# A change to a kernel

A Trainium2 kernel in Tile. Each change is traced through the code before it is run; then its result is given, and at the end why.

## The inputs

From the reference program:

~~~python
D_MODEL = 1024
BATCH = 1
SEQ = 512
DEPTH = 2
N_MEM = 256
N_A_LAYERS = DEPTH // 2
N_B_LAYERS = DEPTH - N_A_LAYERS
QBLOCK = 128
TOK_HEADS = 12
HEAD_DIM = 64
MEM_HEADS = 4
MEM_HEAD_DIM = 64
TOK_WIDTH = TOK_HEADS * HEAD_DIM
MEM_WIDTH = MEM_HEADS * MEM_HEAD_DIM
MIX_WIDTH = TOK_WIDTH + MEM_WIDTH
MLA_Q_RANK = 256
MLA_KV_RANK = 128
MLA_NOPE = 64
MLA_ROPE = 32
MLA_V = HEAD_DIM
ROPE_THETA = 10000.0
MLA_IN = MLA_Q_RANK + MLA_KV_RANK + MLA_ROPE + MEM_WIDTH
NSA_GROUPS = 2
NSA_HPG = TOK_HEADS // NSA_GROUPS
NSA_BRANCHES = 3
CMP_LEN = 32
CMP_STRIDE = 16
CMP_HIDDEN = 256
SEL_LEN = 64
SEL_TOPK = 16
WINDOW = 512
NSA_IN = TOK_WIDTH + TOK_HEADS * NSA_BRANCHES + MEM_WIDTH
NSA_KV = NSA_BRANCHES * 2 * NSA_GROUPS * HEAD_DIM
D_FF = 2816
DN_ALPHA = (2 * DEPTH) ** 0.25
DN_BETA = (8 * DEPTH) ** -0.25
LN_EPS = 1e-5
RMS_EPS = 1e-6
NEG = -1e30
FORCE_BONUS = 1e4
kernel_name = "yoco_mla_nsa_macaron_deepnorm_mem"
_drawn_inputs = setup_inputs
def setup_inputs(seed: int = 0) -> dict:
    key = jax.random.key(seed)
    ks = jax.random.split(key, 20)
    def nrm(k, shape, fan_in, gain=1.0):
        return jax.random.normal(k, shape, jnp.float32) * (gain * fan_in ** -0.5)
    def gain(k, shape):
        return 1.0 + 0.02 * jax.random.normal(k, shape, jnp.float32)
    return {
        "x": jax.random.normal(ks[0], (BATCH, SEQ, D_MODEL), jnp.float32),
        "mem": jax.random.normal(ks[1], (BATCH, N_MEM, D_MODEL), jnp.float32),
        "ln_g": gain(ks[2], (DEPTH, 3, D_MODEL)),
        "ln_b": 0.02 * jax.random.normal(ks[3], (DEPTH, 3, D_MODEL), jnp.float32),
        "ffn_w_gu": nrm(ks[4], (DEPTH, 2, D_MODEL, 2 * D_FF), D_MODEL),
        "ffn_w_down": nrm(ks[5], (DEPTH, 2, D_FF, D_MODEL), D_FF, DN_BETA),
        "w_mem_kv": nrm(ks[6], (DEPTH, D_MODEL, 2 * MEM_WIDTH), D_MODEL),
        "w_out": nrm(ks[7], (DEPTH, MIX_WIDTH, D_MODEL), MIX_WIDTH, DN_BETA),
        "mla_w_in": nrm(ks[8], (N_A_LAYERS, D_MODEL, MLA_IN), D_MODEL),
        "mla_q_norm_g": gain(ks[9], (N_A_LAYERS, MLA_Q_RANK)),
        "mla_kv_norm_g": gain(ks[10], (N_A_LAYERS, MLA_KV_RANK)),
        "mla_w_uq": nrm(ks[11], (N_A_LAYERS, MLA_Q_RANK, TOK_HEADS * (MLA_NOPE + MLA_ROPE)), MLA_Q_RANK),
        "mla_w_ukv": nrm(ks[12], (N_A_LAYERS, MLA_KV_RANK, TOK_HEADS * (MLA_NOPE + MLA_V)), MLA_KV_RANK),
        "nsa_w_in": nrm(ks[13], (N_B_LAYERS, D_MODEL, NSA_IN), D_MODEL),
        "nsa_w_kv": nrm(ks[14], (D_MODEL, NSA_KV), D_MODEL),
        "cmp_pos": 0.1 * jax.random.normal(ks[15], (2, CMP_LEN, HEAD_DIM), jnp.float32),
        "cmp_w1": nrm(ks[16], (2, CMP_LEN * HEAD_DIM, CMP_HIDDEN), CMP_LEN * HEAD_DIM),
        "cmp_b1": 0.02 * jax.random.normal(ks[17], (2, CMP_HIDDEN), jnp.float32),
        "cmp_w2": nrm(ks[18], (2, CMP_HIDDEN, HEAD_DIM), CMP_HIDDEN),
    }
def setup_inputs(seed=0):
    import zlib
    import numpy as np
    out = dict(_drawn_inputs(seed))
    spreads = {}
    factors = {'mla_q_norm_g': 8.0,
     'mla_kv_norm_g': 8.0,
     'cmp_pos': 5.886,
     'cmp_b1': 28.247,
     'mem': 3.036,
     'w_mem_kv': 2.87}
    for name, (base, spread) in spreads.items():
        noise = np.random.default_rng([zlib.crc32(name.encode()), seed]).standard_normal(out[name].shape)
        drawn = base * np.exp(spread * noise) if base else spread * noise
        out[name] = __import__('jax').numpy.asarray(drawn.astype(out[name].dtype))
    for name, factor in factors.items():
        out[name] = (out[name] * factor).astype(out[name].dtype)
    return out
~~~

## The kernel

This version passes the check below. Parts that the changes do not touch are left out, as marked.

~~~python
import math
from contextlib import ExitStack
import numpy as np
import concourse.bass as bass
import concourse.tile as tile
from concourse import mybir
from concourse._compat import with_exitstack
F32 = mybir.dt.float32
F32R = mybir.dt.float32r
BF16 = mybir.dt.bfloat16
AF = mybir.ActivationFunctionType
ALU = mybir.AluOpType
AX = mybir.AxisListType
PSUM = bass.MemoryType.PSUM
P = 128
T = 512
D = 1024
NT = 4
NKT = 8
NFF = 22
HEADS = 12
NPAIR = 6
ALPHA = 4.0 ** 0.25
LN_EPS = 1e-5
RMS_EPS = 1e-6
NEG = -1e30
GROUPS = ((0, "sssds"), (5, "dsdsd"), (10, "sdsd"), (14, "sdsd"), (18, "sdsd"))
NKEY = 1024
MIXORDER = (6, 7, 0, 1, 2, 3, 4, 5)
P_OFF = (0, 128, 384, 768)
GELU_C = math.sqrt(2.0 / math.pi)
def _unit_order():
    order = []
    def ffn(l, f, s):
        for m0, items in GROUPS:
            m = m0
            for it in items:
                if it == "d":
                    order.extend((f"g{i}", (l, f, m), 1024, s) for i in range(4))
                else:
                    order.extend(("gu", (l, f, m, g), 1024, s) for g in range(2))
                m += 1
            for i in range(m0, m):
                order.append(("dn", (l, f, i), 1024, s))
    ffn(0, 0, 0)
    for l in range(2):
        for i in range(4):
            order.append(("wm", (l, i), 1024, 0))
    for i in range(4):
        order.append(("wc", (i,), 832, 0))
    for i in range(2):
        order.append(("wqm", (i,), 1024, 0))
    order.append(("wuv", (), 768, None))
    order.append(("wuk", (), 768, None))
    for i in range(3):
        order.append(("wuq", (i,), 1024, None))
    for k in MIXORDER:
        order.append(("wo", (0, k), 1024, 1))
    ffn(0, 1, 1)
    for i in range(4):
        order.append(("wkf", (i,), 1024, 1))
    for i in range(2):
        order.append(("wvv", (i,), 1024, 1))
    for j in range(2):
        for i in range(4):
            order.append(("w1", (j, i), 1024, 1))
        order.append(("w2", (j,), 256, 1))
    ffn(1, 0, 1)
    for i in range(3):
        order.append(("wgq", (i,), 876, 1))
    for i in range(6):
        order.append(("wq", (i,), 1024, 1))
    for k in MIXORDER:
        order.append(("wo", (1, k), 1024, 2))
    ffn(1, 1, 2)
    return order
@with_exitstack
def tile_trunk(ctx: ExitStack, tc, a: dict, out):
    nc = tc.nc
    order = _unit_order()
    const = ctx.enter_context(tc.tile_pool(name="const", bufs=1))
    wraw = ctx.enter_context(tc.tile_pool(name="wraw", bufs=4))
    wring = ctx.enter_context(tc.tile_pool(name="wring", bufs=3))
    x_dram = [tc.dram_tile([NT, P, D], F32, name=f"x_dram{l}") for l in range(2)]
    m_dram = [tc.dram_tile([P, 1024], F32, name=f"m_dram{l}") for l in range(2)]
    class W:
        pos = 0
        done = 0
        scope = None
        extra = None
        count = 0
        early = 0
        ready = {}
    def load(src, n=1024):
        raw = wraw.tile([P, 1024], F32, name="wraw")
        nc.sync.dma_start(raw[:, :n], src)
        return raw
    def combined(name, idx):
        l, f, m = idx
        lo, up = slice(0, 512), slice(512, 1024)
        op = nc.vector.tensor_tensor
        if name == "g0":
            W.g = load(a["gu"][l, f, m, 0])
            return W.g
        if name == "g1":
            W.u = load(a["gu"][l, f, m, 1])
            W.s = wraw.tile([P, 1024], F32, name="wraw")
            op(W.s[:, up], W.g[:, lo], W.u[:, lo], op=ALU.subtract)
            op(W.u[:, lo], W.u[:, lo], W.u[:, up], op=ALU.add)
            return W.u
        if name == "g2":
            op(W.s[:, lo], W.u[:, lo], W.g[:, lo], op=ALU.subtract)
            return W.s
        op(W.g[:, up], W.g[:, up], W.s[:, lo], op=ALU.subtract)
        return W.g[:, up]
    def prep():
        name, idx, n, scope = order[W.done]
        if name in ("g0", "g1", "g2", "g3"):
            raw = combined(name, idx)
            n = 512 if name == "g3" else n
        else:
            src = a[name]
            for i in idx:
                src = src[i]
            raw = load(src, n)
        pool, tag = wring, "r"
        if scope is not None and W.scope is not None:
            W.count += 1
            if W.count % 2:
                pool, tag = W.extra, "x"
        hi = pool.tile([P, 1024], F32R, tag=tag + "h", name="whi")
        lo = pool.tile([P, 1024], F32R, tag=tag + "l", name="wlo")
        nc.scalar.copy(hi[:, :n], raw[:, :n])
        eng = nc.gpsimd if W.scope is None else nc.vector
        eng.tensor_tensor(lo[:, :n], raw[:, :n], hi[:, :n].bitcast(F32), op=ALU.subtract)
        W.ready[W.done] = (hi, lo)
        W.done += 1
    def unit(name, idx, look):
        assert order[W.pos][:2] == (name, tuple(idx)), (order[W.pos], name, idx)
        if W.done <= W.pos:
            prep()
        ahead(look)
        W.pos += 1
        return W.ready.pop(W.pos - 1)
    def ahead(look):
        while W.done < len(order) and W.done <= W.pos + look:
            s = order[W.done][3]
            if s is not None and s != W.scope and not (W.scope is None and W.early < 3):
                break
            if s is not None and W.scope is None:
                W.early += 1
            prep()
    def split(hi, lo, src, scale=None, eng=None):
        eng = eng or nc.vector
        if scale is None:
            nc.scalar.copy(hi, src)
            eng.tensor_tensor(lo, src, hi.bitcast(F32), op=ALU.subtract)
        else:
            nc.scalar.mul(hi, src, scale)
            nc.vector.scalar_tensor_tensor(lo, src, scale, hi.bitcast(F32),
                                           op0=ALU.mult, op1=ALU.subtract)
    def zero(t):
        nc.vector.memset(t.bitcast(F32), 0.0)
    cst = const.tile([P, 400], F32, name="cst")
    nc.gpsimd.dma_start(cst, a["cst"])
    ident = cst[:, 0:128]
    valid = cst[:, 384:385]
    cbf = const.tile([P, 384], BF16, name="cbf")
    nc.vector.tensor_copy(cbf[:, 0:256], cst[:, 0:256])
    nc.vector.tensor_copy(cbf[:, 256:384], cst[:, 128:256])
    identb = cbf[:, 0:128]
    maskb = cbf[:, 128:256]
    maskb2 = cbf[:, 128:384]
    mhalf = cst[:, 385:387]
    class F:
        pass
    class PS:
        pass
    def psum_pool(side, name):
        old = getattr(PS, side + "_st", None)
        if old is not None:
            old.close()
        st = ExitStack()
        pool = st.enter_context(tc.tile_pool(name=f"{name}_{side}", bufs=1, space=PSUM, side=side,
                                             reuse_waits="tile"))
        setattr(PS, side, pool)
        setattr(PS, side + "_st", st)
    def bank(i):
        i %= 8
        return (PS.left if i < 5 else PS.right).tile([P, 512], F32, tag=f"b{i}", name="bank")
    def stile():
        return PS.left.tile([P, 512], F32, tag="s", name="s", bufs=3)
    def jtile():
        return PS.left.tile([P, 512], F32, tag="j", name="j", bufs=2)
    def s2tile():
        return PS.left.tile([P, 1024], F32, tag="s2", name="s2", bufs=2)
    def s1tile():
        return PS.left.tile([P, 512], F32, tag="s1", name="s1")
    def ttile():
        return PS.right.tile([P, 512], F32, tag="t", name="tb", bufs=2)
    def otile():
        return PS.right.tile([P, 512], F32, tag="o", name="o")
    def open_f(scope):
        F.st = ExitStack()
        F.xp = F.st.enter_context(tc.tile_pool(name=f"xp{scope}", bufs=1, reuse_waits="tile"))
        W.extra = F.st.enter_context(tc.tile_pool(name=f"wx{scope}", bufs=3, reuse_waits="tile"))
        F.sm = F.st.enter_context(tc.tile_pool(name=f"sm{scope}", bufs=2, reuse_waits="tile"))
        F.x = [F.xp.tile([P, D], F32, name=f"x{t}") for t in range(NT)]
        F.bk = 0
        W.scope = scope
        W.count = 0
    def close_f():
        F.st.close()
        W.scope = None
        W.extra = None
        W.early = 0
    def right_pool(name, bufs=1):
        st = ExitStack()
        pool = st.enter_context(tc.tile_pool(name=name, bufs=bufs, side="right", reuse_waits="tile"))
        return st, pool
    def load_gb(l, i):
        F.g = F.xp.tile([P, D], F32, tag="g", name="g")
        F.b = F.xp.tile([P, D], F32, tag="b", name="b")
        nc.gpsimd.dma_start(F.g, a["ln_g"][l, i:i + 1, :].to_broadcast([P, D]))
        nc.gpsimd.dma_start(F.b, a["ln_b"][l, i:i + 1, :].to_broadcast([P, D]))
    def new_xt():
        F.xhi = F.xp.tile([P, NKT, T], F32R, tag="xhi", name="xhi")
        F.xlo = F.xp.tile([P, NKT, T], F32R, tag="xlo", name="xlo")
    def residual(t, ps, first, last):
        st = F.sm.tile([P, 4], F32, name="st") if last else None
        for h in range(2):
            xs = F.x[t][:, h * 512:(h + 1) * 512]
            acc = dict(accum_out=st[:, h:h + 1]) if last else {}
            nc.vector.scalar_tensor_tensor(xs, xs, ALPHA if first else 1.0, ps[h],
                                           op0=ALU.mult, op1=ALU.add, **acc)
        return st
    def norm_tile(t, st, spill=None, final=False):
        x = F.x[t]
        nmu, ss, rstd = st[:, 2:3], st[:, 3:4], st[:, 0:1]
        nc.vector.tensor_scalar(nmu, st[:, 0:1], st[:, 1:2], -1.0 / D, op0=ALU.add, op1=ALU.mult)
        junk = F.sm.tile([P, D], BF16, name="junk", bufs=1)
        nc.scalar.activation(junk, x, AF.Square, bias=nmu, accum_out=ss)
        nc.vector.scalar_tensor_tensor(x, x, nmu, F.g, op0=ALU.add, op1=ALU.mult)
        nc.vector.tensor_scalar(ss, ss, 1.0 / D, LN_EPS, op0=ALU.mult, op1=ALU.add)
        nc.gpsimd.tensor_tensor(rstd, ss, mhalf[:, 0:1], op=ALU.pow)
        nc.vector.scalar_tensor_tensor(x, x, rstd, F.b, op0=ALU.mult, op1=ALU.add)
        if final:
            nc.sync.dma_start(out[t * P:(t + 1) * P, :], x)
            return
        for h in range(2):
            pt = bank(2 * t + h)
            for c in range(4):
                k = h * 4 + c
                nc.tensor.transpose(pt[:, c * P:(c + 1) * P], x[:, k * P:(k + 1) * P], ident)
            ptv = pt.rearrange("p (c q) -> p c q", q=P)
            sl = (slice(None), slice(h * 4, h * 4 + 4), slice(t * P, (t + 1) * P))
            split(F.xhi[sl], F.xlo[sl], ptv)
        if spill is not None:
            nc.sync.dma_start(spill[t], x)
    def mm3(ps, ahi, alo, bhi, blo, first, last):
        nc.tensor.matmul(ps, lhsT=ahi, rhs=bhi, start=first, stop=False)
        nc.tensor.matmul(ps, lhsT=ahi, rhs=blo, start=False, stop=False)
        nc.tensor.matmul(ps, lhsT=alo, rhs=bhi, start=False, stop=last)
    def feature_major(w, ps, c0, c1):
        hi, lo = w
        for k in range(NKT):
            nc.tensor.matmul(ps[:, c0:c1], lhsT=hi[:, k * P:(k + 1) * P], rhs=F.xhi[:, k, c0:c1],
                             start=k == 0, stop=False)
            nc.tensor.matmul(ps[:, c0:c1], lhsT=hi[:, k * P:(k + 1) * P], rhs=F.xlo[:, k, c0:c1],
                             start=False, stop=False)
        for k in range(NKT):
            nc.tensor.matmul(ps[:, c0:c1], lhsT=lo[:, k * P:(k + 1) * P], rhs=F.xhi[:, k, c0:c1],
                             start=False, stop=k == NKT - 1)
    def quarter(ps, w, off, xh, xl):
        hi, lo = w
        for k in range(4):
            ks = slice(off + k * P, off + (k + 1) * P)
            nc.tensor.matmul(ps, lhsT=hi[:, ks], rhs=xh[:, k], start=k == 0, stop=False)
            nc.tensor.matmul(ps, lhsT=hi[:, ks], rhs=xl[:, k], start=False, stop=False)
        for k in range(4):
            ks = slice(off + k * P, off + (k + 1) * P)
            nc.tensor.matmul(ps, lhsT=lo[:, ks], rhs=xh[:, k], start=False, stop=k == 3)
    def quarters(k, c):
        v = (slice(None), slice(4 * k, 4 * k + 4), slice(256 * c, 256 * c + 256))
        return F.xhi[v], F.xlo[v]
    def token_forms():
        F.t = {i: [F.fm.tile([P, 4, 256], F32R, tag=f"t{i}{e}", name="t") for e in "hl"] for i in range(1, 5)}
        def temp():
            return wraw.tile([P, 1024], F32, name="wraw").rearrange("p (k q) -> p k q", k=4)
        def op(o, x, y, f):
            x, y = (z.bitcast(F32) if z.dtype == F32R else z for z in (x, y))
            nc.vector.tensor_tensor(o, x, y, op=f)
        def difference(x, y):
            u, v = temp(), temp()
            op(u, x[0], y[0], ALU.subtract)
            op(v, x[1], y[1], ALU.subtract)
            op(u, u, v, ALU.add)
            return u
        b = {(k, c): quarters(k, c) for k in range(2) for c in range(2)}
        u = difference(b[0, 1], b[0, 0])
        split(F.t[1][0], F.t[1][1], u)
        yield
        op(u, b[1, 1][0], u, ALU.subtract)
        op(u, u, b[1, 1][1], ALU.add)
        split(F.t[2][0], F.t[2][1], u)
        op(u, u, b[1, 0][0], ALU.subtract)
        op(u, u, b[1, 0][1], ALU.subtract)
        split(F.t[4][0], F.t[4][1], u)
        yield
        u = difference(b[1, 1], b[0, 1])
        split(F.t[3][0], F.t[3][1], u)
    def prod(ps, w, a, first, last):
        (hi, lo), (ahi, alo), (p0, p1) = w, a, ps
        nc.tensor.matmul(p0, lhsT=ahi, rhs=hi[:, 0:512], start=first, stop=False)
        nc.tensor.matmul(p1, lhsT=ahi, rhs=hi[:, 512:1024], start=first, stop=False)
        nc.tensor.matmul(p0, lhsT=ahi, rhs=lo[:, 0:512], start=False, stop=False)
        nc.tensor.matmul(p1, lhsT=ahi, rhs=lo[:, 512:1024], start=False, stop=False)
        nc.tensor.matmul(p0, lhsT=alo, rhs=hi[:, 0:512], start=False, stop=last)
        nc.tensor.matmul(p1, lhsT=alo, rhs=hi[:, 512:1024], start=False, stop=last)
    def pair(t):
        return [bank(2 * t), bank(2 * t + 1)]
    def token_major(names, lhs, on_tile, n0=0, acc={}):
        n = len(names)
        ws = [unit(*nm, n - 1 - k) for k, nm in enumerate(names[n0:], n0)]
        for t in range(NT):
            ps = acc.get(t) or pair(t)
            for k in range(n0, n):
                prod(ps, ws[k - n0], lhs(k, t), k == 0, k == n - 1)
            on_tile(t, ps)
    def ffn(l, f, i, halves, spill=None, final=False, mid=None, hook=None):
        if (l, f) != (1, 0):
            F.fst = ExitStack()
            F.fm = F.fst.enter_context(tc.tile_pool(name=f"fm{l}{f}", bufs=1, reuse_waits="tile"))
        hst, hp = right_pool(f"h{l}{f}")
        load_gb(l, i)
        for gi, (m0, items) in enumerate(GROUPS):
            n = len(items)
            hhi = hp.tile([P, 5, T], F32R, tag="hhi", name="hhi")
            hlo = hp.tile([P, 5, T], F32R, tag="hlo", name="hlo")
            def fbank():
                F.bk += 1
                return bank(F.bk - 1)
            def evac(j, pg, pu, sg=None):
                sg = sg or hp.tile([P, T], F32, tag="sg", name="sg", bufs=3)
                nc.scalar.activation(sg, pg, AF.Silu)
                nc.vector.scalar_tensor_tensor(sg, sg, 0.5, pu, op0=ALU.mult, op1=ALU.mult)
                split(hhi[:, j, :], hlo[:, j, :], sg)
            def single(j):
                pp = []
                for g in range(2):
                    w = unit("gu", (l, f, m0 + j, g), 4)
                    pp.append(fbank())
                    feature_major(w, pp[g], 0, T)
                evac(j, *pp)
            def seven(j):
                c0, c1 = slice(0, 256), slice(256, 512)
                gs = hp.tile([P, T], F32, tag="sg", name="gs", bufs=3)
                us = hp.tile([P, T], F32, tag="sg", name="us", bufs=3)
# ... lines 359 to 376 left out
                op(us[:, c1], us[:, c0], p45[:, c1], op=ALU.add)
                op(us[:, c0], us[:, c0], p45[:, c0], op=ALU.subtract)
                w = unit("g3", (l, f, m0 + j), 4)
                p3 = fbank()
                quarter(p3[:, c0], w, 0, *quarters(1, 1))
                op(gs[:, c1], gs[:, c1], p3[:, c0], op=ALU.add)
                evac(j, gs, us, gs)
            j = 0
            if gi == 0:
                forms = token_forms()
            if gi == 0 and halves:
                ws, ps = [], []
                for j in range(3):
                    for g in range(2):
                        ws.append(unit("gu", (l, f, m0 + j, g), 0))
                        ps.append(fbank())
                if hook is not None:
                    hook()
                for c in range(2):
                    for w, p in zip(ws, ps):
                        feature_major(w, p, c * 256, c * 256 + 256)
                for j in range(3):
                    next(forms, None)
                    evac(j, ps[2 * j], ps[2 * j + 1])
                j = 3
                items = items[3:]
            for it in items:
                if gi == 0:
                    next(forms, None)
                if it == "d":
                    if gi == 0:
                        for _ in forms:
                            pass
                    seven(j)
                else:
                    single(j)
                j += 1
            last = gi == len(GROUPS) - 1
            if gi == 2 and mid is not None:
                mid()
            def on_tile(t, ps):
                st = residual(t, ps, gi == 0, last)
                if last:
                    if t == 0 and not final:
                        new_xt()
                    norm_tile(t, st, spill, final)
            token_major([("dn", (l, f, m0 + j)) for j in range(n)],
                        lambda k, t: (hhi[:, k, t * P:(t + 1) * P], hlo[:, k, t * P:(t + 1) * P]),
                        on_tile)
        hst.close()
    class M:
        pass
    def memory_pool():
        M.st, M.mp = right_pool("memp")
    def memory_load():
        M.hi = M.mp.tile([P, NKT, 256], F32R, name="mhi")
        M.lo = M.mp.tile([P, NKT, 256], F32R, name="mlo")
        for h in range(2):
            hs = slice(4 * h, 4 * h + 4)
            mr = M.mp.tile([P, 4, 256], F32, tag="kv", name="mr")
            tc.keep_in_program_order(nc.sync.dma_start(mr, a["memT"][:, hs]))
            split(M.hi[:, hs], M.lo[:, hs], mr)
    def memory_kv():
        mhi, mlo, mp = M.hi, M.lo, M.mp
        for l in range(2):
            kv = mp.tile([P, 1024], F32, tag="kv", name="kv")
# ... lines 443 to 460 left out
    def flipped(pget, js, par, eng):
        tb = ttile()
        for c, (j, i) in enumerate(js):
            nc.tensor.transpose(tb[:, c * P:(c + 1) * P], pget(i, j), ident)
        n = len(js) * P
        pt = F.pt.tile([P, T], F32, tag=f"pt{par}", name="pt", bufs=2)
        (nc.scalar.copy if eng else nc.vector.tensor_copy)(pt[:, :n], tb[:, :n])
        return pt
    GROUPS_J = (([(0, 0), (0, 1), (0, 2), (0, 3)], ((0, 0, 512, 0),)),
                ([(1, 1), (1, 2), (1, 3)], ((1, 0, 384, 128),)),
                ([(2, 2), (2, 3), (3, 3)], ((2, 0, 256, 256), (3, 256, 384, 384))))
    def causal_values(schedule, branches, pget, v, last, eng):
        groups = [(r, js, segs) for r in range(branches) for js, segs in GROUPS_J]
        pts = {}
        for n, part in enumerate(schedule):
# ... lines 476 to 488 left out
    def mix_tile(k):
        return F.mp.tile([P, 2, T], F32R, tag=f"mx{k}", name="mix")
    def memory_operands(l):
        F.kv = kv = F.mp.tile([P, 1024], F32, tag="mx1", name="mkv")
        nc.sync.dma_start(kv, m_dram[l])
        F.qm = [mix_tile(5), mix_tile(4)]
        F.km = [mix_tile(3), mix_tile(2)]
        for pr in range(2):
            km = F.km[pr]
            nc.gpsimd.memset(km[0:64, :, 256:512].bitcast(F32), 0.0)
            nc.gpsimd.memset(km[64:128, :, 0:256].bitcast(F32), 0.0)
            for r, c in ((0, 0), (64, 256)):
                split(km[r:r + 64, 0, c:c + 256], km[r:r + 64, 1, c:c + 256],
                      kv[r:r + 64, pr * 256:pr * 256 + 256])
    def memory_scores(tile):
        F.pm = []
        for u in range(4):
            pr, par = divmod(u, 2)
            c = slice(par * 256, par * 256 + 256)
            pp = F.mp.tile([P, NT, 256], F32, tag=("mx6", "mx7", "mx0", "mx3")[u], name="pm")
            nm = F.mp.tile([P, NT], F32, tag="nm", name="nm", bufs=2)
            rs = F.mp.tile([P, NT], F32, tag="rs", name="rs", bufs=2)
# ... lines 511 to 542 left out
    def put_mix(k):
        m = mix_tile(k)
        F.mix[k] = m
        split(m[:, 0, :], m[:, 1, :], F.o)
    def paced(n, gen):
        for _ in range(n):
            next(gen, None)
            yield
        for _ in gen:
            pass
    def pipeline(scores, others, values, tail):
        for _ in scores:
            next(others, None)
            next(values, None)
        psum_pool("left", "out")
        run_all(values, tail, others)
    def run_all(*gens):
        live = list(gens)
        while live:
            for g in list(live):
                try:
                    next(g)
                except StopIteration:
                    live.remove(g)
    def mla_in(cT):
        tst, tp = right_pool("mtmp", 2)
        rope = tp.tile([P, 2, NT, 32], F32, name="rope", bufs=1)
        nc.gpsimd.dma_start(rope, a["rope"])
        gbc = tp.tile([P, 384], F32, name="gbc", bufs=1)
        nc.gpsimd.dma_start(gbc[:, 0:256], a["mla_q_norm_g"].to_broadcast([P, 256]))
        nc.gpsimd.dma_start(gbc[:, 256:384], a["mla_kv_norm_g"].to_broadcast([P, 128]))
        ws = [unit("wc", (i,), 3 - i) for i in range(4)]
        for t in range(NT):
# ... lines 576 to 581 left out
            ss = tp.tile([P, 2], F32, name="ss")
            junk = tp.tile([P, 256], F32, name="junk", bufs=1)
# ... lines 584 to 587 left out
            rr = tp.tile([P, 2], F32, name="rr")
            nc.gpsimd.tensor_tensor(rr, ss, mhalf, op=ALU.pow)
            c = tp.tile([P, 512], F32, name="c")
# ... lines 591 to 594 left out
            r1 = tp.tile([P, 32], F32, name="r1")
            r2 = tp.tile([P, 32], F32, name="r2")
# ... lines 597 to 612 left out
    def mla_heads(cT):
        st = ExitStack()
        hp = st.enter_context(tc.tile_pool(name="mh", bufs=1, reuse_waits="tile"))
        F.pt = hp
        va = hp.tile([P, NT, 768], F32, name="va")
        kx = [[hp.tile([P, 2, T], F32R, name=f"k{e}{i}") for i in range(2)] for e in ("e", "o")]
        cs = hp.tile([P, 2, T], F32, name="cs")
# ... lines 620 to 624 left out
        def vproj(t):
            if not uv:
                uv.append(unit("wuv", (), 2))
            whi, wlo = uv[0]
            q = slice(t * P, (t + 1) * P)
            for g in range(2):
                p = jtile()
                c = slice(g * 384, g * 384 + 384)
                mm3(p[:, 0:384], cT[:, 0, 2, q], cT[:, 1, 2, q], whi[:, c], wlo[:, c], True, True)
                (nc.vector.tensor_copy if g else nc.scalar.copy)(va[:, t, c], p[:, 0:384])
                yield
# ... lines 636 to 648 left out
        def project(u):
# ... lines 650 to 668 left out
            f = hp.tile([P, T], F32, tag="f", name="f", bufs=2)
            qt = hp.tile([P, 2, T], F32R, tag="qt", name="qt", bufs=4)
# ... lines 671 to 674 left out
        def head(u):
            nm = hp.tile([P, NT], F32, tag="nm", name="nm", bufs=3)
            rs = hp.tile([P, NT], F32, tag="rs", name="rs", bufs=3)
            pp = hp.tile([P, 1280], F32, tag="p", name="pp", bufs=5)
# ... lines 679 to 699 left out
        def values(pr):
            pps = [pbuf.pop(2 * pr), pbuf.pop(2 * pr + 1)]
            F.o = otile()
            def pget(e, r, i, j):
                return pps[e][:, P_OFF[i] + j * P:P_OFF[i] + (j + 1) * P]
            def v(e, r, j):
                return va[:, j, (2 * pr + e) * 64:(2 * pr + e) * 64 + 64]
            yield from causal_values(SCHED, 1, pget, v, True, lambda g, e: (g + e) % 2)
            put_mix(pr)
        SCHED = ("a0", "b0", "", "x0 a1", "b1", "x1 a2", "b2", "", "x2")
        def scores():
            yield from memory_scores(lambda n: stile())
            for u in range(HEADS):
                yield from head(u)
        def all_values():
            for _ in range(6):
                yield
            yield from paced(12, memory_values())
            for pr in range(NPAIR):
                yield from values(pr)
# ... lines 720 to 723 left out
    def shared_pool():
        S.st = ExitStack()
        sp = S.st.enter_context(tc.tile_pool(name="shared", bufs=1, reuse_waits="tile"))
        S.ke = sp.tile([P, 2, NKEY], F32R, name="ke")
        S.ko = sp.tile([P, 2, NKEY], F32R, name="ko")
        S.v = sp.tile([P, NT, 2, P], F32, name="sv")
        S.kc = sp.tile([P, 2, 2, P], F32R, name="skc")
        S.vc = sp.tile([P, 2, P], F32, name="svc")
    def shared_kv(zp):
        nc.gpsimd.memset(S.kc.bitcast(F32), 0.0)
        nc.gpsimd.memset(S.vc, 0.0)
        alk = zp.tile([P, NKEY], F32, tag="z2", name="alk")
        nc.gpsimd.dma_start(alk, a["alk"])
        nc.scalar.copy(S.ke[64:128, 1, :], alk[64:128, :])
        nc.scalar.copy(S.ko[0:64, 1, :], alk[0:64, :])
        pos = zp.tile([P, 2, 16], F32, name="pos")
        nc.gpsimd.dma_start(pos, a["cpos"])
        b1 = zp.tile([64, 2, 256], F32, name="b1")
        nc.gpsimd.dma_start(b1, a["cmp_b1"].to_broadcast([64, 2, 256]))
        ws = [unit("wkf", (i,), 4) for i in range(4)]
        ps = [bank(i) for i in range(4)]
        for c in range(2):
            for i in range(4):
                feature_major(ws[i], ps[i], c * 256, c * 256 + 256)
        zz = []
        for j in range(2):
            z2 = zp.tile([P, 2, 528], F32, tag="z2", name="z2")
            nc.scalar.copy(z2[0:64, 0, 0:512], ps[j][0:64, :])
            nc.scalar.copy(z2[64:128, 1, 0:511], ps[j][64:128, 1:512])
            nc.vector.tensor_copy(z2[0:64, 1, 0:512], ps[j][64:128, :])
            nc.vector.tensor_copy(z2[64:128, 0, 0:511], ps[j][0:64, 1:512])
            zh = zp.tile([P, 2, 16, 64], F32R, tag="zh", name="zh", bufs=2)
# ... lines 756 to 782 left out
        for j in range(2):
# ... lines 784 to 790 left out
            hb = zp.tile([64, 256], F32, tag="hb", name="hb")
            u = zp.tile([64, 256], F32, tag="u", name="u")
# ... lines 793 to 803 left out
            hT = zp.tile([P, 2, 2, 64], F32R, tag="hT", name="hT")
# ... lines 805 to 823 left out
    def query(pr, qf, qx):
        q = qf[:, pr].bitcast(F32)
        for e in range(2):
            qt = qx[e].bitcast(F32)
            r, o = (slice(64 * e, 64 * e + 64), slice(64 - 64 * e, 128 - 64 * e))
            n = 64 if pr < 2 else 12
            nc.gpsimd.dma_start(qx[e][o.start:o.start + n, 1, :], a["alq"][pr + 6 * e, 0:n])
            nc.sync.dma_start(qt[r, :, :], q[r, 0:1, :].to_broadcast([64, 2, T]))
            nc.sync.dma_start(qt[o, 0, :], q[r, 1, :])
    def block_scores(g, qf, ps, pool, tag, bufs=1):
        for v in range(2):
            mm3(ps, S.kc[:, v, 0], S.kc[:, v, 1], qf[:, 2 * g + v, 0], qf[:, 2 * g + v, 1], v == 0, v == 1)
        ct = pool.tile([P, T], F32, tag=tag, name="ct", bufs=bufs)
        nc.scalar.copy(ct, ps)
        return ct
    def block_softmax(pc, g, ct, gt, tb, pool, tag, tp, bufs=1):
        al = pool.tile([P, T], F32, tag=tag, name="al", bufs=bufs)
# ... lines 841 to 844 left out
        m = tp.tile([P, 16], F32, name="m")
        r = tp.tile([P, NT, 2, 2], F32, name="r")
# ... lines 847 to 858 left out
    def nsa_in(gt, qf):
        tst, tp = right_pool("ntmp", 2)
        ws = [unit("wgq", (i,), 5 - i) for i in range(3)]
        wq = [unit("wq", (i,), 2 - i) for i in range(3)]
        def gates_qmem(t):
# ... lines 864 to 870 left out
            c = F.xp.tile([P, 256], F32, tag=("g", "b")[t % 2], name="c")
# ... lines 872 to 877 left out
        def q_out(i, p):
            split(qf[:, i, 0, :], qf[:, i, 1, :], p, scale=0.125)
# ... lines 880 to 893 left out
        for i in range(3, NPAIR):
# ... lines 895 to 897 left out
            if i == 3:
# ... lines 899 to 901 left out
                F.pc = F.mp.tile([P, 2, NT, 4, 32], F32, tag="mx2", name="pc")
# ... lines 903 to 908 left out
    def nsa_heads(gt, qf):
        st = ExitStack()
        hp = st.enter_context(tc.tile_pool(name="nh", bufs=1, reuse_waits="tile"))
        F.pt = hp
        F.qx.append([hp.tile([P, 2, T], F32R, name=f"q{e}") for e in ("e", "o")])
        ptc = hp.tile([P, 3, T], F32, name="ptc")
        pbuf = {}
        def others():
            for pr in range(1, NPAIR):
                query(pr, qf, F.qx[pr % 2])
                for _ in range(8):
                    yield
        def blocks(pc, g):
            tb = ttile()
            for i in range(NT):
                nc.tensor.transpose(tb[:, i * P:(i + 1) * P], pc[:, i].rearrange("p s n -> p (s n)"), ident)
            nc.scalar.copy(ptc[:, g], tb)
        def weigh(rs, gi):
            nc.vector.scalar_tensor_tensor(rs, rs, 1e-30, gi, op0=ALU.max, op1=ALU.mult)
            nc.vector.reciprocal(rs, rs)
        def head(u):
            nm = hp.tile([P, NT, 2], F32, tag="nm", name="nm", bufs=3)
            rs = hp.tile([P, NT, 2], F32, tag="rs", name="rs", bufs=3)
            pp = hp.tile([P, 2560], F32, tag="p", name="pp", bufs=5)
# ... lines 933 to 960 left out
        def values(pr):
            pps = [pbuf.pop(2 * pr), pbuf.pop(2 * pr + 1)]
            F.o = otile()
            def pget(e, r, i, j):
                o = 2 * P_OFF[i] + r * (i + 1) * P + j * P
                return pps[e][:, o:o + P]
            def v(e, r, j):
                return S.v[:, j, r, 64 * e:64 * e + 64]
            yield from causal_values(SCHED, 2, pget, v, False, lambda g, e: (g + e) % 2)
            nc.tensor.matmul(F.o, lhsT=S.vc[:, pr % 2], rhs=ptc[:, pr // 2], start=False, stop=True)
            put_mix(pr)
        SCHED = ("a0 b0", "a1 x0", "b1 a2", "x1 b2", "x2 a3 b3", "a4 x3", "b4 a5", "x4 b5", "x5")
        def first():
            yield from memory_values()
            for g in range(2):
                blocks(F.pc[:, g], g)
                yield
        def scores():
            for u in range(HEADS):
                yield from head(u)
        def all_values():
            yield from paced(10, first())
            for pr in range(NPAIR):
                if pr == 1:
                    ct = block_scores(2, qf, ttile(), hp, "ct")
                elif pr == 2:
                    pc = hp.tile([P, NT, 4, 32], F32, name="pc")
                    block_softmax(pc, 2, ct, gt, ttile(), hp, "al", hp)
                elif pr == 3:
                    blocks(pc, 2)
                yield from values(pr)
        pipeline(scores(), others(), all_values(), out_early(1))
        st.close()
    NOUT = 3
    def out_lhs(k, t):
        m = F.mix[MIXORDER[k]]
        return m[:, 0, t * P:(t + 1) * P], m[:, 1, t * P:(t + 1) * P]
    def out_early(l):
        F.wo, F.acc = [], {t: pair(t) for t in range(2)}
        for k in range(NOUT):
            F.wo.append(unit("wo", (l, MIXORDER[k]), NOUT - 1 - k))
            for t in range(2):
                prod(F.acc[t], F.wo[k], out_lhs(k, t), k == 0, False)
                yield
    def out_proj(l):
        load_gb(l, 1)
        for t in range(NT):
            nc.sync.dma_start(F.x[t], x_dram[l][t])
        F.acc.update({t: pair(t) for t in range(2, NT)})
        for k in range(NOUT):
            for t in range(2, NT):
                prod(F.acc[t], F.wo[k], out_lhs(k, t), k == 0, False)
        def on_tile(t, ps):
            st = residual(t, ps, True, True)
            if t == 0:
                new_xt()
            norm_tile(t, st)
        token_major([("wo", (l, k)) for k in MIXORDER], out_lhs, on_tile, NOUT, F.acc)
    for side in ("left", "right"):
        psum_pool(side, "f0")
    open_f(0)
    new_xt()
    sst, sp = right_pool("x0")
    prep()
    for c in range(2):
        for e in range(2):
            xr = sp.tile([P, 4, 256], F32, name="xr", bufs=4)
            nc.sync.dma_start(xr, a["xT"][c, e])
            k, q = slice(e * 4, e * 4 + 4), slice(c * 256, (c + 1) * 256)
            split(F.xhi[:, k, q], F.xlo[:, k, q], xr)
        prep()
    sst.close()
    memory_pool()
    def load_x():
        for t in range(NT):
            tc.keep_in_program_order(nc.sync.dma_start(F.x[t], a["x"][t]))
    ffn(0, 0, 0, True, spill=x_dram[0], mid=memory_load, hook=load_x)
    F.fst.close()
    memory_kv()
    F.mix = {}
    mst, F.mp = right_pool("mix0")
    memory_operands(0)
    ast, ap = right_pool("ain0")
    cT = ap.tile([P, 2, 4, T], F32R, name="cT")
# ... lines 1045 to 1061 left out
    F.mix = {}
    mst, F.mp = right_pool("mix1")
    memory_operands(1)
    ast, ap = right_pool("ain1")
    gt = ap.tile([P, NT, 36], F32, name="gt")
    qf = ap.tile([P, NPAIR, 2, T], F32R, name="qf")
# ... lines 1068 to 1071 left out
    nsa_heads(gt, qf)
    psum_pool("right", "f2")
    ast.close()
    open_f(2)
    out_proj(1)
    mst.close()
    ffn(1, 1, 2, True, final=True)
    F.fst.close()
    close_f()
    S.st.close()
    PS.left_st.close()
    PS.right_st.close()
    assert W.pos == len(order)
def _slopes(n):
    def pow2(k):
        s = 2.0 ** (-8.0 / k)
        return [s ** (i + 1) for i in range(k)]
    c = 2 ** math.floor(math.log2(n))
    return np.asarray(pow2(c) + pow2(2 * c)[0::2][:n - c], np.float32)
def _round12(v):
    m, e = np.frexp(np.asarray(v, np.float64))
    return np.ldexp(np.round(m * 4096.0) / 4096.0, e)
# ... lines 1094 to 1096 left out
    cst = np.zeros((P, 400), f)
# ... lines 1098 to 1112 left out
    cs = np.zeros((P, 2, T), f)
# ... lines 1114 to 1152 left out
def _layout(inp):
    g = {k: np.asarray(v) for k, v in inp.items()}
    o = {}
    x = g["x"][0]
    o["x"] = x.reshape(NT, P, D)
    o["xT"] = x.T.reshape(2, 4, P, 2, 256).transpose(3, 0, 2, 1, 4)
    o["memT"] = g["mem"][0].T.reshape(NKT, P, 256).transpose(1, 0, 2)
    o["ln_g"], o["ln_b"] = g["ln_g"], g["ln_b"]
    o["gu"] = g["ffn_w_gu"].reshape(2, 2, 8, P, 2, NFF, P).transpose(0, 1, 5, 4, 3, 2, 6).reshape(
        2, 2, NFF, 2, P, 1024)
    o["dn"] = g["ffn_w_down"].reshape(2, 2, NFF, P, D)
    wm = g["w_mem_kv"]
    wk = wm[:, :, 0:256].reshape(2, 8, P, 2, P).transpose(0, 3, 2, 1, 4).reshape(2, 2, P, 1024)
    wv = wm[:, :, 256:512].reshape(2, 2, 4, P, 256).transpose(0, 1, 3, 2, 4).reshape(2, 2, P, 1024)
    o["wm"] = np.concatenate([wk, wv], 1)
    rows0 = np.arange(1024)
    rows1 = np.concatenate([np.concatenate([np.arange(64) + p * 64, np.arange(64) + (p + 6) * 64])
                            for p in range(6)] + [np.arange(768, 1024)])
    o["wo"] = np.stack([g["w_out"][0][rows0], g["w_out"][1][rows1]]).reshape(2, 8, P, D)
    wi = g["mla_w_in"][0]
    o["wc"] = wi[:, 0:416].reshape(4, 2, P, 416).transpose(0, 2, 1, 3).reshape(4, P, 832)
    o["wqm"] = wi[:, 416:672].reshape(8, P, 2, P).transpose(2, 1, 0, 3).reshape(2, P, 1024)
    o["mla_q_norm_g"] = g["mla_q_norm_g"]
    o["mla_kv_norm_g"] = g["mla_kv_norm_g"]
    wkv = g["mla_w_ukv"][0].reshape(P, HEADS, 2, 64)
    o["wuk"] = wkv[:, :, 0].reshape(P, 768)
    o["wuv"] = wkv[:, :, 1].reshape(P, 768)
    wq = g["mla_w_uq"][0].reshape(2, P, HEADS, 96)
    nope, x1, x2 = wq[..., 0:64], wq[..., 64:80], wq[..., 80:96]
    ev = np.concatenate([nope, x1, x2, x2, x1], -1)[:, :, 0::2]
    od = np.concatenate([x1, x2, x2, x1, nope], -1)[:, :, 1::2]
    uq = np.stack([ev, od], 3)
    o["wuq"] = uq.reshape(2, P, 3, 2, 2, P).transpose(2, 1, 3, 4, 0, 5).reshape(3, P, 1024)
    ni = g["nsa_w_in"][0]
    gq = ni[:, 768:1060].reshape(8, P, 292)
    gq = np.concatenate([gq, gq[0:1]], 0)
    o["wgq"] = gq.reshape(3, 3, P, 292).transpose(0, 2, 1, 3).reshape(3, P, 876)
    qc = ni[:, 0:768].reshape(8, P, 2, 6, 64)
    o["wq"] = qc.transpose(3, 1, 0, 2, 4).reshape(6, P, 1024)
    kv = g["nsa_w_kv"].reshape(8, P, 3, 2, P)
    fm = np.stack([kv[:, :, 0, 0], kv[:, :, 0, 1], kv[:, :, 1, 0], kv[:, :, 2, 0]])
    o["wkf"] = fm.transpose(0, 2, 1, 3).reshape(4, P, 1024)
    vv = np.concatenate([kv[:, :, 1, 1], kv[:, :, 2, 1]], -1)
    o["wvv"] = vv.reshape(2, 4, P, 256).transpose(0, 2, 1, 3).reshape(2, P, 1024)
    o["w1"] = g["cmp_w1"].reshape(2, 4, 4, P, 256).transpose(0, 1, 3, 2, 4).reshape(2, 4, P, 1024)
    w2 = g["cmp_w2"].reshape(2, 2, P, 64)
    o["w2"] = np.concatenate([w2, w2], -1).transpose(0, 2, 1, 3).reshape(2, P, 256)
    o["cpos"] = g["cmp_pos"].reshape(2, 16, P).transpose(2, 0, 1)
    o["cmp_b1"] = g["cmp_b1"].reshape(1, 2, 256)
    o.update(_constants())
    return {k: np.ascontiguousarray(v) for k, v in o.items()}
def kernel(**inputs):
    import concourse.bacc as bacc
    from concourse.bass_utils import run_bass_kernel_spmd
    nc = bacc.Bacc("TRN2", target_bir_lowering=False, num_devices=1)
    arrays, aps = {}, {}
    for name, v in _layout(inputs).items():
        arrays[f"in_{name}"] = v
        aps[name] = nc.dram_tensor(f"in_{name}", v.shape, mybir.dt.from_np(v.dtype), kind="ExternalInput").ap()
    out = nc.dram_tensor("out_0", (T, D), F32, kind="ExternalOutput").ap()
    with tile.TileContext(nc) as tc:
        tile_trunk(tc, aps, out)
    r = run_bass_kernel_spmd(nc, [arrays], core_ids=[0])
    return np.asarray(r.results[0]["out_0"]).reshape(1, T, D)
~~~

## The check

Each version is built for the chip and then run in the instruction-level simulator with its race detector on. The run must end, and the outputs must be finite and agree with the reference within bounds. A version can fail by a data race, a semaphore race, a deadlock, NaN or inf, wrong values, a read of memory that it has not written, or a refusal by the build. The simulator fills memory that was never written with NaN and refuses most reads of bytes that still belong to an earlier tile. Tile gives a tile its slot at its first write; tiles of one tag take their slots in the order in which the code first writes them, while other ready work may be reordered; a deadlock over slots is found when the kernel is built.

## Change 1, to the kernel above

~~~diff
--- before.py
+++ after.py
@@ -93,7 +93,8 @@
         ready = {}
     def load(src, n=1024):
         raw = wraw.tile([P, 1024], F32, name="wraw")
-        nc.sync.dma_start(raw[:, :n], src)
+        for c in ((slice(0, n),) if W.done else (slice(0, 512), slice(512, 1024))):
+            nc.sync.dma_start(raw[:, c], src[:, c])
         return raw
     def combined(name, idx):
         l, f, m = idx
@@ -130,9 +131,9 @@
                 pool, tag = W.extra, "x"
         hi = pool.tile([P, 1024], F32R, tag=tag + "h", name="whi")
         lo = pool.tile([P, 1024], F32R, tag=tag + "l", name="wlo")
-        nc.scalar.copy(hi[:, :n], raw[:, :n])
         eng = nc.gpsimd if W.scope is None else nc.vector
-        eng.tensor_tensor(lo[:, :n], raw[:, :n], hi[:, :n].bitcast(F32), op=ALU.subtract)
+        for c in ((slice(0, n),) if W.done else (slice(0, 512), slice(512, 1024))):
+            split(hi[:, c], lo[:, c], raw[:, c], eng=eng)
         W.ready[W.done] = (hi, lo)
         W.done += 1
     def unit(name, idx, look):
@@ -166,8 +167,6 @@
     ident = cst[:, 0:128]
     valid = cst[:, 384:385]
     cbf = const.tile([P, 384], BF16, name="cbf")
-    nc.vector.tensor_copy(cbf[:, 0:256], cst[:, 0:256])
-    nc.vector.tensor_copy(cbf[:, 256:384], cst[:, 128:256])
     identb = cbf[:, 0:128]
     maskb = cbf[:, 128:256]
     maskb2 = cbf[:, 128:384]
@@ -218,11 +217,11 @@
         st = ExitStack()
         pool = st.enter_context(tc.tile_pool(name=name, bufs=bufs, side="right", reuse_waits="tile"))
         return st, pool
-    def load_gb(l, i):
+    def load_gb(l, i, eng=nc.gpsimd):
         F.g = F.xp.tile([P, D], F32, tag="g", name="g")
         F.b = F.xp.tile([P, D], F32, tag="b", name="b")
-        nc.gpsimd.dma_start(F.g, a["ln_g"][l, i:i + 1, :].to_broadcast([P, D]))
-        nc.gpsimd.dma_start(F.b, a["ln_b"][l, i:i + 1, :].to_broadcast([P, D]))
+        eng.dma_start(F.g, a["ln_g"][l, i:i + 1, :].to_broadcast([P, D]))
+        eng.dma_start(F.b, a["ln_b"][l, i:i + 1, :].to_broadcast([P, D]))
     def new_xt():
         F.xhi = F.xp.tile([P, NKT, T], F32R, tag="xhi", name="xhi")
         F.xlo = F.xp.tile([P, NKT, T], F32R, tag="xlo", name="xlo")
@@ -240,13 +239,16 @@
         nc.vector.tensor_scalar(nmu, st[:, 0:1], st[:, 1:2], -1.0 / D, op0=ALU.add, op1=ALU.mult)
         junk = F.sm.tile([P, D], BF16, name="junk", bufs=1)
         nc.scalar.activation(junk, x, AF.Square, bias=nmu, accum_out=ss)
-        nc.vector.scalar_tensor_tensor(x, x, nmu, F.g, op0=ALU.add, op1=ALU.mult)
+        y = F.sm.tile([P, D], F32, name="y", bufs=1) if final else x
+        nc.vector.scalar_tensor_tensor(y, x, nmu, F.g, op0=ALU.add, op1=ALU.mult)
         nc.vector.tensor_scalar(ss, ss, 1.0 / D, LN_EPS, op0=ALU.mult, op1=ALU.add)
         nc.gpsimd.tensor_tensor(rstd, ss, mhalf[:, 0:1], op=ALU.pow)
+        if final:
+            for c in (slice(0, 512), slice(512, 1024)):
+                nc.vector.scalar_tensor_tensor(x[:, c], y[:, c], rstd, F.b[:, c], op0=ALU.mult, op1=ALU.add)
+                nc.sync.dma_start(out[t * P:(t + 1) * P, c], x[:, c])
+            return
         nc.vector.scalar_tensor_tensor(x, x, rstd, F.b, op0=ALU.mult, op1=ALU.add)
-        if final:
-            nc.sync.dma_start(out[t * P:(t + 1) * P, :], x)
-            return
         for h in range(2):
             pt = bank(2 * t + h)
             for c in range(4):
@@ -332,7 +334,8 @@
             F.fst = ExitStack()
             F.fm = F.fst.enter_context(tc.tile_pool(name=f"fm{l}{f}", bufs=1, reuse_waits="tile"))
         hst, hp = right_pool(f"h{l}{f}")
-        load_gb(l, i)
+        if hook is None:
+            load_gb(l, i)
         for gi, (m0, items) in enumerate(GROUPS):
             n = len(items)
             hhi = hp.tile([P, 5, T], F32R, tag="hhi", name="hhi")
@@ -392,6 +395,7 @@
                         ps.append(fbank())
                 if hook is not None:
                     hook()
+                    load_gb(l, i, nc.sync)
                 for c in range(2):
                     for w, p in zip(ws, ps):
                         feature_major(w, p, c * 256, c * 256 + 256)
@@ -1021,15 +1025,26 @@
     open_f(0)
     new_xt()
     sst, sp = right_pool("x0")
+    cold = sp.tile([P, 512], BF16, name="cold")
+    nc.vector.memset(cold, 0.0)
+    pc = bank(7)
+    for i in range(12):
+        nc.tensor.matmul(pc, lhsT=cold[:, 0:P], rhs=cold, start=i == 0, stop=i == 11)
     prep()
     for c in range(2):
         for e in range(2):
             xr = sp.tile([P, 4, 256], F32, name="xr", bufs=4)
-            nc.sync.dma_start(xr, a["xT"][c, e])
-            k, q = slice(e * 4, e * 4 + 4), slice(c * 256, (c + 1) * 256)
-            split(F.xhi[:, k, q], F.xlo[:, k, q], xr)
-        prep()
+            q = slice(c * 256, (c + 1) * 256)
+            for i in ((0, 2), (2, 4)) if c == 0 else ((0, 4),):
+                i = slice(*i)
+                nc.sync.dma_start(xr[:, i], a["xT"][c, e][:, i])
+                k = slice(e * 4 + i.start, e * 4 + i.stop)
+                split(F.xhi[:, k, q], F.xlo[:, k, q], xr[:, i])
+        for i in range((3,0)[c]):
+            prep()
     sst.close()
+    nc.vector.tensor_copy(cbf[:, 0:256], cst[:, 0:256])
+    nc.vector.tensor_copy(cbf[:, 256:384], cst[:, 128:256])
     memory_pool()
     def load_x():
         for t in range(NT):
~~~

### Trace

1. The diff, hunk by hunk.
   - `load`: while `W.done` is 0 the DMA into `raw` becomes two 512-column DMAs; otherwise one DMA of `n` columns.
   - `prep`: hi/lo writes go through `split`, in two halves for the first unit.
   - `cbf` copies move from the top to after `sst.close()`.
   - `load_gb` takes a queue argument.
   - `norm_tile`: with `final`, a new tile `y`, `[P, 1024]` F32, one slot, in `F.sm`; the last multiply-add and the output DMA run in halves.
   - `ffn`: `load_gb` is skipped at the head when `hook` is set, and called on `nc.sync` after the hook.
   - Start-up: new tile `cold` in `sp`, 12 matmuls into `bank(7)`, sub-slices of `xr`, and `prep()` counts 1, 3, 0.

2. `load` and `prep`. The first call has `W.done == 0`, unit `("gu", (0,0,0,0), 1024, 0)`. Slices 0:512 and 512:1024 cover all of `raw`, and the same pair covers `hi` and `lo`. `W.done += 1` comes after both uses, so the pairs agree. Later, `wc` has n = 832: `raw[:, 0:832]` from a source of 832 columns, as before. In `combined`, `g0` comes far beyond unit 0, so a single slice 0:1024 results. `split(..., eng=eng)` with `scale` None emits `nc.scalar.copy(hi, src)` and `eng.tensor_tensor(lo, ...)`, the pair that was removed. Bytes and dtypes are unchanged.

3. Do four early `prep()` calls overrun a ring? `W.scope` is 0 after `open_f(0)`. Counts 1, 2, 3, 4 choose x, r, x, r. In `ffn`, six units with look 0 follow: for pos 0 to 3, `W.done` is 4 and `ahead(0)` does nothing while `W.done > W.pos`. After pos 3, units 4 and 5 are prepared as x and r. Six live pairs use x three times and r three times, exactly three slots each. `wraw` has four slots, each freed by its split. No slot waits on something later; the ring closes.

4. `cbf`. Views `identb`, `maskb`, `maskb2` are made at the top but hold no data. `norm_tile` transposes with `ident`, which is in `cst`. The printed code before `sst.close()` never reads `cbf`; its readers would sit in omitted heads, traced after the copies. Writes come first in the code, so Tile orders them.

5. The dummy matmuls. `cold` is zeroed whole by VectorE before any read. Operands: lhsT `[128,128]` BF16, rhs `[128,512]` BF16, output 512 fp32, which is exactly one 2 KiB bank. `start` at i = 0 and `stop` at i = 11. Does the group disturb a later group in bank 7? `F.bk` starts at 0, so the six opening outputs use banks 0 to 5; the next takes 6, then 7. The tag `b7` has one slot, so the later tile waits for these matmuls, and its own first matmul has `start`. The Trainium skill (PSUM page) says that such a matmul clears the written-bits over the bank and quadrants and overwrites. Zeros leave no trace. The name `pc` in the outer function is shadowed by parameters and local assignments wherever printed code uses it.

6. `xr`. `a["xT"]` is `(2, 2, P, 4, 256)`, so `[c, e][:, 0:2]` is `[P, 2, 256]`, matching `xr[:, 0:2]`. For c = 0, e = 1, second piece: k = 6:8, q = 0:256. For c = 1: i = 0:4, k = 0:4 and 4:8, q = 256:512. All of `xhi` and `xlo` is written. Four `xr` tiles fit four slots.

7. `load_gb`. Only `ffn(0,0,...)` passes a hook, and it has `halves` True, so the call runs once at gi = 0. `F.g` and `F.b` are first read in `norm_tile` at the last group. Source rows broadcast by `to_broadcast`, legal as a DMA source on that queue. `out_proj` and the other `ffn` calls keep the default.

8. `norm_tile` with `final`. `y` is fully written from `x`, `nmu`, `F.g`; each half of `x` is then rewritten from `y`, `rstd`, `F.b[:, c]`, and its DMA follows. `junk` reads `x` before that rewrite, and the tracked write-after-read orders it. `y` has one slot; tile t = 1 waits for both readers of t = 0, which depend on nothing later. The arithmetic is the old one.

9. Does `y` find room? It costs 4096 bytes per partition in the pool `sm2`, open during `ffn(1,1,2)`. Growth against a nearly full memory calls for a sum in bytes:
   - `const`: 1600 + 768 = 2368.
   - `wraw`: 4 × 4096 = 16384.
   - `wring`: two tags × 3 × 4096 = 24576.
   - shared: 8192 + 8192 + 4096 + 2048 + 1024 = 23552; `S.st.close()` is after the last `ffn`.
   - `xp2`: x 16384, g and b 8192, xhi and xlo 32768 (made in `out_proj` by `new_xt()`) = 57344.
   - `wx2`: two tags × 3 × 4096 = 24576.
   - `sm2`: junk 2048, st about 64.
   - `fm11`: eight tiles × 4096 = 32768, since `(l, f) != (1, 0)`.
   - `h11`: 10240 + 10240 + 3 × 2048 = 26624.
   Running total: 2368, 18752, 43328, 66880, 124224, 148800, 150912, 183680, 210304.

10. The Trainium skill (SBUF page) gives 224 KiB active less a 16 KiB descriptor scratch, about 208 KiB, or 212992 bytes. The old total of 210304 fits with 2688 to spare. With `y` it is 214400, which is 1408 above. Can any item be absent? `mst.close()` and `ast.close()` already precede this `ffn`, and neither is counted. `F.fst.close()` and `close_f()` come after it. `hst.close()` is the last line of `ffn`, after the final `token_major` calls `norm_tile`. So `fm11`, `h11`, `xp2`, `wx2` and the shared pool are all open when `y` is asked for. The omitted `seven` lines can only add to this.

11. Does `cold` add a second excess? `x0` holds 16384 + 1024 bytes before `fm00`, `h00` and `memp` open, and it is closed by then. With neither shared nor FFN pools present it is far below the limit.

12. Forecast. Ordering, indices, written bytes and the bank reuse close at steps 2 to 8. The remaining fault is the allocation of `y` in `sm2`, certain on every schedule if the usable size is 208 KiB as stated; the margin by which it misses is small. The expected first failure is a build refusal for lack of SBUF.

Verdict before the run: the build refuses it (chance of passing: 25 in 100).

### Result

The version was refused by the build.

~~~text
ValueError: Not enough space for pool "h11" with 26 kb per partition, max_allocated=0 in MemoryType.SB. There was 24.46875 kb per partition left
  Pool allocated at kernel.py:218
  line 1229, in kernel: tile_trunk(tc, aps, out)
~~~

## Trying a fix

Steps 9 and 10 found this: `y` adds 4096 bytes to `sm2`. Pool `h11` asks 26 kb and 24.46875 kb is left, 1568 bytes short. The repair needs existing bytes for `y`, separate from `x`; the four `wraw` slots are idle by then.

~~~diff
--- before.py
+++ after.py
@@ -240,5 +240,5 @@
         junk = F.sm.tile([P, D], BF16, name="junk", bufs=1)
         nc.scalar.activation(junk, x, AF.Square, bias=nmu, accum_out=ss)
-        y = F.sm.tile([P, D], F32, name="y", bufs=1) if final else x
+        y = wraw.tile([P, 1024], F32, name="wraw") if final else x
         nc.vector.scalar_tensor_tensor(y, x, nmu, F.g, op0=ALU.add, op1=ALU.mult)
         nc.vector.tensor_scalar(ss, ss, 1.0 / D, LN_EPS, op0=ALU.mult, op1=ALU.add)
~~~

Without `y` in `sm2`, `h11` should see 28.46875 kb against its 26 kb. The shape and tag of `wraw` are unchanged, so that pool does not grow. Every weight is split before the final `token_major` reaches `norm_tile`, and four `y` tiles meet four slots, so no wait should close a cycle. What remains is a fault in the new start-up that the build refusal hid; steps 2 to 8 make that unlikely. Chance of passing: 87 in 100.

The patched version passed the check.

The run confirms that `h11` fits once `y` takes `wraw` slots, and that the rest of the change passes the check, though no run tested those hunks alone and the patched version was not run on a chip. The patch cures the fault and gives up no part of the change. "The repair needs existing bytes for `y`" is too strong: a `y` of half the columns, 2048 bytes, used in turn for each half, would fit in the 2528 to spare; no run tried it. No other printed place needs mending.

## Why change 1 failed

The rule, that all pools open together must fit one partition, comes from the build's message. Only `ffn(1, 1, 2, True, final=True)` takes the branch that makes `y`, so only the scope-2 `sm` pool grows. Before the change `h11` had 2528 bytes to spare. That margin protected the earlier kernel, although the shared pool stays open until after this `ffn`.

On a chip. The build refuses this version, so no program exists and nothing reaches a chip.

The trace in hindsight. The forecast was right, and steps 9 and 10 decided it.

Step 10's "2688 to spare" should be 2528, and its "1408 above" should be 1568. The sum is 160 bytes low if the limit is 212992; the printed lines do not name the difference.

Step 12's "allocation of `y` in `sm2`" names the wrong pool: `sm2` was placed, and `h11` was refused.

The size in the message also shows that the omitted `seven` lines add nothing to `h11`. The refused build ran nothing, so it left ordering, bank reuse and the early `prep()` calls open. The patched version keeps those lines and passed the check.

To carry over. When a change adds a tile to a pool, add up in bytes every pool open at that pool's tightest moment, including pools opened later; the build may name a later pool that no longer fits.
